# A change to a kernel

A Trainium2 kernel in raw Bass. Each change is traced through the code before it is run; then its result is given, and at the end why.

## The inputs

From the reference program:

~~~python
D_MODEL = 2048
BATCH = 1
SEQ = 256
DEPTH = 1
DEC_BATCH = 8
DEC_SEQ = 8
PAST_LEN = 2048
PAGE_SIZE = 128
HG_HEADS = 8
HG_DK = 128
HG_DV = 128
HG_WIDTH = HG_HEADS * HG_DV
HG_CHUNK = 64
DA_HEADS = 8
DA_DH = 64
DA_DV = 2 * DA_DH
DA_WIDTH = DA_HEADS * DA_DV
N_BUCKETS = 32
REL_MAX_DISTANCE = 128
Q_BLOCK = 128
D_FF = ((8 * D_MODEL // 3 + 255) // 256) * 256
RMS_EPS = 1e-6
NEG_INF = -1e30
_IN_SIZES = (HG_HEADS * HG_DK, HG_HEADS * HG_DK, HG_WIDTH, HG_WIDTH,
             2 * DA_HEADS * DA_DH, 2 * DA_HEADS * DA_DH, DA_WIDTH, D_MODEL, D_MODEL)
IN_SPLIT_POINTS = tuple(int(s) for s in np.cumsum(_IN_SIZES)[:-1])
N_IN = int(sum(_IN_SIZES))
kernel_name = 'hgrn2_diffattn_gated_hybrid_step'
_drawn_inputs = setup_inputs
def setup_inputs(seed: int = 0) -> dict:
    key = jax.random.key(seed)
    ks = jax.random.split(key, 26)
    n_pages = PAST_LEN // PAGE_SIZE
    n_used = DEC_BATCH * n_pages
    n_pool = n_used + max(1, n_used // 4)
    f32 = jnp.float32
    def nrm(k, shape, scale):
        return jax.random.normal(k, shape, f32) * scale
    def gain(k, shape):
        return 1.0 + 0.02 * jax.random.normal(k, shape, f32)
    page_table = jax.random.permutation(ks[5], n_pool)[:n_used].reshape(DEC_BATCH, n_pages).astype(jnp.int32)
    return {
        'x_prompt': nrm(ks[0], (BATCH, SEQ, D_MODEL), 1.0),
        'x_sample': nrm(ks[1], (DEC_BATCH, DEC_SEQ, D_MODEL), 1.0),
        'cache_k': nrm(ks[2], (DEPTH, n_pool, PAGE_SIZE, 2 * DA_HEADS, DA_DH), 1.0),
        'cache_v': nrm(ks[3], (DEPTH, n_pool, PAGE_SIZE, DA_HEADS, DA_DV), 1.0),
        'state_hgrn': nrm(ks[4], (DEPTH, DEC_BATCH, HG_HEADS, HG_DK, HG_DV), 0.5),
        'page_table': page_table,
        'norm_mix_pre': gain(ks[6], (DEPTH, D_MODEL)),
        'norm_mix_post': gain(ks[7], (DEPTH, D_MODEL)),
        'norm_ffn_pre': gain(ks[8], (DEPTH, D_MODEL)),
        'norm_ffn_post': gain(ks[9], (DEPTH, D_MODEL)),
        'w_in': nrm(ks[10], (DEPTH, D_MODEL, N_IN), D_MODEL ** -0.5),
        'hg_lb_logits': nrm(ks[11], (DEPTH + 1, HG_HEADS * HG_DK), 0.1),
        'hg_norm_w': gain(ks[12], (DEPTH, HG_DV)),
        'da_lambda_q1': nrm(ks[13], (DEPTH, DA_DH), 0.1),
        'da_lambda_k1': nrm(ks[14], (DEPTH, DA_DH), 0.1),
        'da_lambda_q2': nrm(ks[15], (DEPTH, DA_DH), 0.1),
        'da_lambda_k2': nrm(ks[16], (DEPTH, DA_DH), 0.1),
        'da_subln_w': gain(ks[17], (DEPTH, DA_DV)),
        'rel_bias_table': nrm(ks[18], (N_BUCKETS, 2 * DA_HEADS), 0.5),
        'w_branch_hg': nrm(ks[19], (DEPTH, HG_WIDTH, D_MODEL), HG_WIDTH ** -0.5),
        'w_branch_da': nrm(ks[20], (DEPTH, DA_WIDTH, D_MODEL), DA_WIDTH ** -0.5),
        'w_out': nrm(ks[21], (DEPTH, D_MODEL, D_MODEL), D_MODEL ** -0.5),
        'w_ffn_up': nrm(ks[22], (DEPTH, D_MODEL, 2 * D_FF), D_MODEL ** -0.5),
        'w_ffn_down': nrm(ks[23], (DEPTH, D_FF, D_MODEL), D_FF ** -0.5),
    }
def setup_inputs(seed=0):
    import zlib
    import numpy as np
    out = dict(_drawn_inputs(seed))
    spreads = {}
    factors = {'norm_mix_post': 3.429,
     'norm_ffn_pre': 3.44,
     'norm_ffn_post': 4.814,
     'hg_norm_w': 6.201,
     'da_subln_w': 4.38}
    for name, (base, spread) in spreads.items():
        noise = np.random.default_rng([zlib.crc32(name.encode()), seed]).standard_normal(out[name].shape)
        drawn = base * np.exp(spread * noise) if base else spread * noise
        out[name] = jnp.asarray(drawn.astype(out[name].dtype))
    for name, factor in factors.items():
        out[name] = (out[name] * factor).astype(out[name].dtype)
    return out
~~~

## The kernel

This version passes the check below. Parts that the changes do not touch are left out, as marked.

~~~python
from contextlib import ExitStack
import concourse.bass as bass
from concourse import mybir
ALU = mybir.AluOpType
ACT = mybir.ActivationFunctionType
AX_X = mybir.AxisListType.X
F32 = mybir.dt.float32
F32R = mybir.dt.float32r
I32 = mybir.dt.int32
P = 128
D_MODEL, D_FF = 2048, 5632
SEQ, NB, NQ = 256, 8, 8
T = SEQ + NB * NQ
HEADS, MAPS, DH, DV = 8, 16, 64, 128
PAGE, PAGES, POOL = 128, 16, 160
PAST = PAGE * PAGES
CHUNK, CHUNKS = 64, T // 64
# ... lines 18 to 66 left out
class Steps:
    def __init__(self, sem, names, lead=0):
        self.sem, self.names, self.lead, self.next = sem, names.split(), lead, 0
    def at(self, rnd, name):
        return len(self.names) * (rnd + self.lead) + self.names.index(name) + 1
    def begin(self):
        self.next = 0
    def done(self, ins, name):
        assert self.names[self.next] == name, (self.names[self.next], name)
        self.next += 1
        ins.then_inc(self.sem, 1)
    def last(self, rnd):
        return self.at(rnd, self.names[-1])
def build(nc, xT, ck, cv, st, pt, w_in, w_hg, w_da, w_out, w_up, w_dn, nrm, hgw, lbl, lamv,
          table, c_ident, c_scan, c_causal, c_own, c_pick, c_hot, c_coef,
          y_T, k_T, v_T, h_p, h_s):
    with ExitStack() as ctx:
        def sb(name, shape, dt=F32, where=None):
            return (where or ctx).enter_context(nc.sbuf_tensor(name, shape, dt))
        def sem(name):
            return ctx.enter_context(nc.semaphore(name))
        uT = nc.dram_tensor("uT", (N_U, P, T), F32, kind="Internal").ap()
        bias_rows = nc.dram_tensor("bias_rows", (MAPS, P, BIAS_L), F32, kind="Internal").ap()
        v_rows = nc.dram_tensor("v_rows", (NB * NQ, HEADS, DV), F32, kind="Internal").ap()
        w_hi = [sb(f"w_hi{j}", [P, 1024], F32R) for j in range(HALVES)]
        w_lo = [sb(f"w_lo{j}", [P, 1024], F32R) for j in range(HALVES)]
        ident = sb("ident", [P, P])
# ... lines 94 to 104 left out
        o_hg, o_da = o_all[:, 0:HEADS, :], o_all[:, HEADS:, :]
        stage = [sb(f"stage{j}", [P, 4, T]) for j in range(2)]
        ps = ctx.enter_context(nc.psum_tensor("ps", [P, 8, 512], F32))
# ... lines 108 to 117 left out
        lb_t = sb("lb_t", [P, 8, HEADS], F32, at_in)
# ... lines 119 to 123 left out
        v_all = sb("v_all", [NB * NQ, HEADS * DV], F32, at_x)
# ... lines 125 to 131 left out
        at_r = ExitStack()
        mq, mk, mv = (sb(n, [P, T], F32, at_r) for n in ("mq", "mk", "mv"))
        s0 = sb("s0", [P, NB, DV], F32, at_r)
        mb = sb("mb", [P, 2, 2 * P], F32, at_r)
        q_rows = sb("q_rows", [P, HEADS, 32], F32, at_r)
# ... lines 137 to 143 stand in the diff
        l_all = sb("l_all", [P, 2], F32, at_r)
        w_row = sb("w_row", [P, 1], F32, at_r)
        mx = sb("mx", [P, 4], F32, at_r)
        nmx = sb("nmx", [P, 4], F32, at_r)
        sm = sb("sm", [P, 4], F32, at_r)
        rc = sb("rc", [P, 4], F32, at_r)
        state = sb("state", [P, 2, DV], F32, at_r)
        s_mid = sb("s_mid", [P, DV], F32, at_r)
        q_pad = sb("q_pad", [P, 4, 3 * NQ], F32, at_r)
        i_smp = sb("i_smp", [P, 4, 2, 2 * NQ], F32, at_r)
        kd_smp = sb("kd_smp", [P, 4, 2, 2 * NQ], F32, at_r)
        s_all = sb("s_all", [P, PAST + NQ], F32, at_r)
        n_e = sb("n_e", [P, T], F32, at_r)
# ... lines 157 to 163 left out
        qg_all = sb("qg_all", [P, T + CHUNK], F32, at_h)
        qg = qg_all[:, 0:T]
        v_tok = sb("v_tok", [P, 2, P], F32, at_h)
        i_tok = sb("i_tok", [P, 3, DV], F32, at_h)
        kd_tok = sb("kd_tok", [P, 3, P], F32, at_h)
        i_own = sb("i_own", [P, NB // 2, DV], F32, at_h)
        s_at = sb("s_at", [P, 2, 3 * P], F32, at_h)
        pd2 = sb("pd2", [P, 3 * P], F32, at_h)
        pd = sb("pd", [P, 3 * P], F32, at_h)
        pdt = pd2.rearrange("p (c k) -> p c k", c=3)
        e_neg = pd2[:, 0:T]
# ... lines 175 to 184 stand in the diff
        n_rs, n_rs2 = n_sq[:, 0:T], n_sq[:, T:]
        sq_all = sb("sq_all", [P, T + SEQ], F32, at_mix)
        at_mix.close()
        at_r.close()
        at_in.close()
# ... lines 190 to 196 left out
        s_smp = sb("s_smp", [P, HEADS * NB * NQ], F32, at_branch)
# ... lines 198 to 200 left out
        br_hi = [x_hi[:, 0:HEADS, :], sb("br_hi1", [P, HEADS, T], F32R, at_branch)]
        br_lo = [x_hi[:, HEADS:, :], sb("br_lo1", [P, HEADS, T], F32R, at_branch)]
# ... lines 203 to 230 left out
        u_pe = Steps(sem("u_pe"), "bias ss")
        u_act = Steps(sem("u_act"), "h0 s0 h1 s1 h2 s2 h3 s3 h4 s4 h5 s5 h6 s6 lb_e lam_e h7 s7 root")
        u_vec = Steps(sem("u_vec"), "ones tab l0 l1 a1 l2 a2 l3 a3 l4 a4 l5 a5 lb_max lb_d lam_p lam_d l6 a6 l7 a7 sum bias_vec"
                      " lb_s lb_r lb omlb lam1 lam2 neg cf rs")
        copied = sem("copied")
        bias_stored = sem("bias_stored")
        new_v_turned, new_v_kept, new_v_stored = sem("new_v_turned"), sem("new_v_kept"), sem("new_v_stored")
# ... lines 238 to 244 stand in the diff
        h_pool = Steps(sem("h_pool"), "stored", 1)
        head_stored = sem("head_stored")
        page_used = sem("page_used")
        mix_landed = sem("mix_landed")
        v_n_landed = sem("v_n_landed")
        k_pe = Steps(sem("k_pe"), "new s0 s1 s2 s3", 1)
        k_pool = Steps(sem("k_pool"), "ss", 1)
        k_act = Steps(sem("k_act"), "q silu g0 g1 g2 g3 p sq rt rt_da", 1)
        k_vec = Steps(sem("k_vec"), "new silu m0 m1 m2 near m3 mx nmx r w rs on og rs_da da", 1)
        v_pe = Steps(sem("v_pe"), "pt pn new ot", 1)
        v_act = Steps(sem("v_act"), "p0 pn o ot", 1)
        v_vec = Steps(sem("v_vec"), "p1 o", 1)
        q_zero = sem("q_zero")
        d_pe = Steps(sem("d_pe"), "ss")
        d_act = Steps(sem("d_act"), "h6 hh sq rt dh0 dh1")
        d_vec = Steps(sem("d_vec"), "l6 hl r n dl0 dl1")
        b_act = Steps(sem("b_act"), "e0 e1 e2 e3 hi0 hi1")
        b_vec = Steps(sem("b_vec"), "yh0 yh1 yd0 sum0 lo0 yd1 sum1 lo1")
        gate_landed = [sem(f"gate_landed{b}") for b in range(4)]
        x_back = sem("x_back")
        m_act = Steps(sem("m_act"), "c0 c1 c2 c3 sq")
        m_vec = Steps(sem("m_vec"), "part sum", 1)
        e_pe = Steps(sem("e_pe"), "ss rs")
        l_act = Steps(sem("l_act"), "q0 c0 q1 c1 q2 c2 q3 c3")
        l_vec = Steps(sem("l_vec"), "s0 s1 s2")
        e_act = Steps(sem("e_act"), "rt ha rs h0 h1 sq0 h2 h3 sq1 h4 h5 sq2 h6 h7 sq3 rt2")
        e_vec = Steps(sem("e_vec"), "rs na xa n0 x0 la l0 n1 x1 n2 x2 l1 n3 x3 l2 n4 x4 l3 n5 x5 l4"
                      " t0 n6 x6 l5 n7 x7 l6 t1 l7 t2 t3 sum rs2")
        e_pe2 = Steps(sem("e_pe2"), "ss")
        f_act = Steps(sem("f_act"), "e")
        f_vec = Steps(sem("f_vec"), "g gs u act")
        down_done = sem("down_done")
        g_act = Steps(sem("g_act"), "c0 c1 c2 c3 c4 c5 c6 c7 q0 q1 w")
        g_vec = Steps(sem("g_vec"), "p0 s0 p1 s1")
        t_act = Steps(sem("t_act"), "q0 w0 q1 w1 q2 w2 q3 w3 q4 w4 q5 w5 q6 w6 q7 w7")
        t_vec = Steps(sem("t_vec"), "s0 s1 s2 s3 s4 s5 s6")
        y_pe = Steps(sem("y_pe"), "ss rs p0 p1 p2 p3 p4")
        y_act = Steps(sem("y_act"), "rt y0 y1 y2 y3 y4")
        y_vec = Steps(sem("y_vec"), "rs n0 n1 n2 n3 n4 m5 y5 m6 y6 m7 y7 m8 y8")
# ... lines 284 to 286 left out
        def w_granule(w, q, n):
            return w.rearrange("s q p n -> q s p n")[q][bass.ds(n, 1)].rearrange("a p n -> (a p) n")
# ... lines 289 to 292 left out
        def split_hi(act, r, slot, use, first=False):
# ... lines 294 to 296 left out
            act.activation(w_hi[slot % HALVES][:, :], raw[slot][:, :], ACT.Copy).then_inc(hi_ready, 1)
# ... lines 298 to 302 left out
        def first_hi(act, r, slot, use):
# ... lines 304 to 306 left out
            act.activation(w_hi[slot % HALVES][:, :], raw[slot][:, :], ACT.Copy).then_inc(hi_ready, 1)
# ... lines 308 to 313 left out
        def round_hi(act, r, kind, q):
# ... lines 315 to 317 left out
            act.activation(w_hi[q % HALVES][:, :], raw[ring_of(r).slot[kind, q]][:, :], ACT.Copy).then_inc(hi_ready, 1)
# ... lines 319 to 374 left out
        NT = [(0, P), (P, P), (2 * P, CHUNK)]
# ... lines 376 to 391 left out
        def token_roots(act, bank, at):
            act.activation(root[:, 0:2], ps[:, bank:bank + 2, at], ACT.Sqrt, scale=1.0 / D_MODEL, bias=eps_c[:, 0:1])
            return act.activation(root[0:CHUNK, 2:3], ps[0:CHUNK, bank, at + 1:at + 2], ACT.Sqrt, scale=1.0 / D_MODEL,
                                  bias=eps_c[0:CHUNK, 0:1])
        def spread_roots(pe, bank):
            for c, (t0, n) in enumerate(NT):
                ins = pe.matmul(ps[:, bank, t0:t0 + n], root[0:n, c:c + 1].broadcast_to([n, P]), ident[0:n, 0:n],
# ... lines 399 to 402 left out
                pe.matmul(ps[:, 7, 0:P], ones[:, :], ones[:, :], start=True, stop=True)
        def bank_ready(eng, s, m, r_end):
            if m < 3:
                eng.wait_ge(set_done, 3 * s + m + 1)
            else:
# ... lines 408 to 414 stand in the diff
            for m in range(2):
                skew = bass.AP(bias_rows.tensor, (2 * h + m) * (P * BIAS_L) + P - 1,
                               [[BIAS_L - 1, P], [1, 2 * P]])
                pool.dma_start(mb[:, m, :], skew).then_inc(head_landed, 16)
        def state_load(pool, h):
            pool.wait_ge(h_vec.sem, h_vec.at(h, "nmax"))
            pool.dma_start(s0[:, :, :], st.rearrange("b h p v -> h p b v")[
                bass.ds(h, 1)].rearrange("a p b v -> (a p) b v")).then_inc(s0_landed, 16)
        def read_set(dve, s, to, stored, bank=0):
# ... lines 424 to 431 left out
        def act_head(act, q, h):
            x = stage[0]
            if q == 1:
                h_act.begin()
                act.wait_ge(set_out, 4 * hg_set(h) + 2)
                act.wait_ge(h_pool.sem, h_pool.last(h - 1))
                h_act.done(act.activation(kin[:, :], x[:, 1, :], ACT.Sigmoid), "ef")
            if q == 2:
                act.wait_ge(h_pe.sem, h_pe.at(h, "vk"))
                h_act.done(act.activation(v_tok[:, :, :], ps[:, 6, 0:2 * P].rearrange("p (c d) -> p c d", c=2),
                                          ACT.Copy), "tok")
                act.wait_ge(h_vec.sem, h_vec.at(h, "kin"))
                h_act.done(act.activation(lg[:, :], fg[:, :], ACT.Ln), "lg")
            if q == 3:
# ... lines 446 to 448 left out
                h_act.done(act.activation(kd[:, :], lg[:, :], ACT.Exp), "eG")
# ... lines 450 to 455 left out
                h_act.done(ins, "p")
            if q == 4:
                act.wait_ge(h_pe.sem, h_pe.at(h, "i_t"))
                h_act.done(by_token(act, i_tok, 6, 2), "i_tok")
            if q == 5:
                act.wait_ge(h_pe.sem, h_pe.at(h, "kd_t"))
                h_act.done(by_token(act, kd_tok, 4, 3), "kd_tok")
            if q == 6:
                act.wait_ge(h_pe.sem, h_pe.at(h, "o_s0"))
                h_act.done(act.activation(i_tok[:, 2, :], ps[:, 6, 2 * P:3 * P], ACT.Copy), "i_smp")
                act.wait_ge(h_pe.sem, h_pe.at(h, "pd_t"))
                h_act.done(act.activation(pdt[:, :, :], ps[:, 5, 0:3 * P].rearrange("p (c d) -> p c d", c=3),
                                          ACT.Copy), "pdt")
            if q == 7:
                act.wait_ge(h_pe.sem, h_pe.at(h, "pv"))
                h_act.done(act.activation(o_da[:, bass.ds(h, 1), 0:SEQ].rearrange("p a t -> p (a t)"),
                                          ps[:, 6, 0:SEQ], ACT.Copy), "o_att")
        def by_token(act, dst, bank, blocks):
            return act.activation(dst[:, 0:blocks, :], ps[:, bank, 0:blocks * P].rearrange("p (c d) -> p c d", c=blocks),
                                  ACT.Copy)
        kg_smp = kg[:, KG_SMP:].rearrange("p (j s t) -> p j s t", j=4, s=2)
# ... lines 477 to 480 left out
        def vec_head(dve, q, h):
# ... lines 482 to 485 left out
            if q == 1:
                h_vec.begin()
                dve.wait_ge(set_out, 4 * hg_set(h) + 3)
                h_vec.done(dve.tensor_copy(i_smp[:, :, 1, :], by_four(x[:, 2, :])), "i_smp")
                dve.wait_ge(h_act.sem, h_act.at(h, "ef"))
                chain(dve.tensor_scalar(fg[:, :], kin[:, :], omlb[:, bass.ds(h, 1)], lb[:, bass.ds(h, 1)],
                                        ALU.mult, ALU.add), "fg")
                h_vec.done(dve.tensor_scalar(kin[:, :], fg[:, :], -1.0, 1.0, ALU.mult, ALU.add), "kin")
                dve.wait_ge(h_pe.sem, h_pe.at(h, "scores"))
# ... lines 495 to 506 left out
            if q == 2:
                dve.wait_ge(h_act.sem, h_act.at(h, "lg"))
                chain(dve.tensor_tensor_scan(G[:, :], scan_keep[:, :], lg[:, :], 0.0, ALU.mult, ALU.add), "G")
                for t0, k, n in ((0, SEQ // CHUNK, CHUNK), (SEQ, NB, NQ)):
# ... lines 511 to 514 left out
            if q == 3:
                dve.wait_ge(h_act.sem, h_act.at(h, "eG"))
                dve.tensor_tensor(qg[:, :], x[:, 0, :], eG[:, :], ALU.mult)
                four = kg[:, 0:6 * CHUNK].rearrange("p (b s t) -> p b s t", b=2, s=3)[:, :, 0:3:2, :]
                dve.tensor_tensor(four, by_chunks(e_neg), by_chunks(kin), ALU.mult)
                dve.tensor_tensor(kg_smp[:, :, 1, :], by_four(e_neg), by_four(kin), ALU.mult)
                dve.tensor_tensor(kd_smp[:, :, 1, :], by_four(kd), by_four(kin), ALU.mult)
                chain(dve.tensor_tensor(kd[:, 0:SEQ], kd[:, 0:SEQ], kin[:, 0:SEQ], ALU.mult), "qk")
                for c in (0, 2):
                    own_end, next_end = (eG[:, CHUNK * k + CHUNK - 1:CHUNK * k + CHUNK] for k in (c, c + 1))
                    at, pair = KG_AT[c], KG_PAIR[c + 1]
                    dve.tensor_scalar(kg[:, pair:pair + CHUNK], kg[:, at:at + CHUNK], own_end, None, ALU.mult)
                    now = slice(CHUNK * c, CHUNK * c + CHUNK)
                    dve.tensor_scalar(kd[:, now], kd[:, now], next_end, None, ALU.mult)
                dve.tensor_scalar(qg_all[:, T:], qg[:, 3 * CHUNK:SEQ], eG[:, 3 * CHUNK - 1:3 * CHUNK], None, ALU.mult)
                q_smp = qg[:, SEQ:T].rearrange("p (j g t) -> p j g t", g=2, t=NQ)
                q_at = q_pad[:, :, :]
                q_two = bass.AP(q_at.tensor, q_at.offset, [list(q_at.ap[0]), [3 * NQ, 4], [2 * NQ, 2], [1, NQ]])
                h_vec.done(dve.tensor_copy(q_two, q_smp), "qkd")
            if q == 4:
                dve.wait_ge(h_act.sem, h_act.at(h, "p"))
# ... lines 536 to 545 left out
            def new_state(b, bank):
                for k in range(4 * b, 4 * b + 4):
                    last = SEQ + NQ * k + NQ - 1
                    ins = dve.scalar_tensor_tensor(s0[:, k, :], s0[:, k, :], eG[:, last:last + 1],
                                                   ps[:, bank, k % 4 * DV:(k % 4 + 1) * DV], ALU.mult, ALU.add)
                return ins
            if q == 5:
                dve.wait_ge(h_pe.sem, h_pe.at(h, "a"))
                dve.sem_inc(passed, 1)
                h_vec.done(dve.copy_predicated(aT[:, :], causal[:, :], ps[:, 5, 0:T]), "aT")
            if q == 6:
                third, fourth = (eG[:, CHUNK * c + CHUNK - 1:CHUNK * c + CHUNK] for c in (2, 3))
                dve.wait_ge(h_pe.sem, h_pe.at(h, "ds"))
                chain(dve.tensor_copy(state[:, 0, :], ps[:, 4, 0:DV]), "st1")
                chain(dve.tensor_scalar(s_mid[:, :], state[:, 0, :], third, None, ALU.mult), "mid")
                h_vec.done(dve.scalar_tensor_tensor(state[:, 1, :], s_mid[:, :], fourth, ps[:, 4, DV:2 * DV],
                                                    ALU.mult, ALU.add), "st2")
                dve.wait_ge(h_act.sem, h_act.at(h, "i_smp"))
                h_vec.done(dve.tensor_tensor(
                    i_own[:, :, :], i_tok[:, 2:3, :].broadcast_to([P, NB // 2, DV]),
                    own[:, :].unsqueeze(2).broadcast_to([P, NB // 2, DV]), ALU.mult), "own")
            if q == 9:
                dve.wait_ge(h_pe.sem, h_pe.at(h, "o"))
                h_vec.done(dve.tensor_copy(o_hg[:, bass.ds(h, 1), :].rearrange("p a t -> p (a t)"),
                                           ps[:, 4, 0:T]), "o")
            if q == 10:
                dve.wait_ge(h_pe.sem, h_pe.at(h, "ds_s"))
                new_state(0, 6)
                h_vec.done(new_state(1, 5), "s_new")
        def pe_head(pe, q, h):
            x = stage[0]
            span = [slice(CHUNK * c, CHUNK * (c + 1)) for c in range(CHUNKS)]
            def to_tokens(src, samples, bank):
                pe.sem_inc(passed, 1)
                for j, tokens in enumerate((src[:, 0:P], src[:, P:SEQ], samples.rearrange("p j s t -> p (j s t)"))):
                    ins = pe.transpose(ps[:, bank, j * P:(j + 1) * P], tokens, ident[:, :])
                return ins
            if q == 0:
# ... lines 584 to 597 stand in the diff
                pe.wait_ge(h_act.sem, h_act.at(h, "tok"))
                h_pe.done(to_tokens(x[:, 2, :], i_smp[:, :, :, :], 6), "i_t")
# ... lines 600 to 609 stand in the diff
                for j in range(3):
                    ins = pe.transpose(ps[:, 5, j * P:(j + 1) * P], pd[:, j * P:(j + 1) * P], ident[:, :])
                h_pe.done(ins, "pd_t")
            if q == 7:
                pe.wait_ge(h_act.sem, h_act.at(h, "o_att"))
                pe.wait_ge(h_vec.sem, h_vec.at(h, "own"))
                for b in range(2):
                    t = slice(CHUNK * b, CHUNK * b + CHUNK)
                    ins = pe.matmul(ps[:, 6 - b, :], kd_tok[t, 2, :], i_own[t, :, :], start=True, stop=True)
# ... lines 619 to 634 stand in the diff
                pe.matmul(ps[:, 6, P:2 * P], v_tok[:, 0, :], pdt[:, 1, :], start=True, stop=False)
                h_pe.done(pe.matmul(ps[:, 6, P:2 * P], v_tok[:, 1, :], pdt[:, 2, :], start=False, stop=True), "pv")
                pe.wait_ge(h_vec.sem, h_vec.at(h, "st2"))
                pe.matmul(ps[:, 4, 0:P], i_tok[:, 0, :], aT[:, 0:P], start=True, stop=True)
                pe.matmul(ps[:, 4, P:SEQ], i_tok[:, 1, :], aT[:, P:SEQ], start=True, stop=False)
                third = qg_all[:, 2 * CHUNK:3 * CHUNK]
                later = bass.AP(third.tensor, third.offset, [list(third.ap[0]), [T - 2 * CHUNK, 2], [1, CHUNK]])
                pe.matmul(ps[:, 4, P:SEQ], state[:, 0, :], later, start=False, stop=True)
                h_pe.done(pe.matmul(ps[:, 4, SEQ:T], i_tok[:, 2, :], aT[:, SEQ:T], start=True, stop=True), "o")
        def store_set(pool, s, at, tile):
            pool.wait_ge(set_out, 4 * s + 4)
            pool.dma_start(uT[bass.ds(tile, 4)].rearrange("c p t -> p c t"), stage[at][:, :, :]).then_inc(u_stored, 16)
        HEAD_STORES = 16 * 2
        def pool_head(pool, h):
            one = bass.ds(h, 1)
            pool.wait_ge(h_vec.sem, h_vec.at(h, "s_new"))
            pool.sem_inc(passed, 1)
# ... lines 652 to 667 left out
        def sync_round(sp, r):
            ring, page_of = ring_of(r), {}
            for kind, q in ring.slot:
                slot = ring.slot[kind, q]
                if kind in "KV":
                    if kind == "K":
                        page_of[q] = sp.value_load(pages[0:1, bass.ds(r * PAGES + q, 1)], min_val=0, max_val=POOL - 1)
                    page = page_of[q]
                    src = (ck if kind == "K" else cv)[bass.ds(page, 1)].rearrange("a p n -> (a p) n")
# ... lines 677 to 681 left out
        def act_pages(act, r, what):
            if what == "q":
                k_act.begin()
                v_act.begin()
                act.wait_ge(mix_landed, MIX_LOADS)
                for m in range(2):
                    own = slice(DH * m, DH * m + DH)
                    act.activation(by_head(q_rows[own, :, :], NQ * m, 64, 48),
                                   q_all[own, :, bass.ds(NQ * r, NQ)].rearrange("p (j e) q -> p j e q", e=2),
                                   ACT.Copy, scale=SCALE)
                k_act.done(act.activation(k_own[:, :, :], k_all[:, :, bass.ds(NQ * r, NQ)], ACT.Copy), "q")
# ... lines 693 to 702 left out
            elif what == "sq":
                act.wait_ge(h_vec.sem, h_vec.at(r, "o"))
                act.activation(n_rs, o_hg[:, bass.ds(r, 1), :].rearrange("p a t -> p (a t)"), ACT.Square)
                k_act.done(act.activation(n_rs2, o_da[:, bass.ds(r, 1), 0:SEQ].rearrange("p a t -> p (a t)"),
                                          ACT.Square), "sq")
            elif what == "rt":
                act.wait_ge(k_pool.sem, k_pool.at(r, "ss"))
                k_act.done(act.activation(n_rs, sq_all[:, 0:T], ACT.Sqrt, scale=1.0 / DV, bias=eps_c[:, 0:1]), "rt")
                k_act.done(act.activation(n_rs2, sq_all[:, T:], ACT.Sqrt, scale=1.0 / DV,
# ... lines 712 to 714 left out
                k_act.done(act.activation(n_e[:, :], stage[0][:, 3, :], ACT.Sigmoid), "silu")
            elif what == "p0":
                act.wait_ge(v_pe.sem, v_pe.at(r, "pt"))
                v_act.done(act.activation(p_keys[:, 0:8, :], ps[:, 6:8, :].rearrange("p b n -> p (b n)").rearrange(
# ... lines 719 to 725 stand in the diff
                v_act.done(act.activation(o_rows[:, :], ps[:, 6, 0:2 * DV], ACT.Copy, scale=w_row[:, 0:1]), "o")
            else:
                act.wait_ge(v_pe.sem, v_pe.at(r, "ot"))
                v_act.done(act.activation(o_second[:, :, :].rearrange("p (j e) q -> p j e q", e=2),
                                          by_head(ps[:, 6, 2 * DV:4 * DV], NQ, 32, DV + 16), ACT.Copy), "ot")
        def vec_pages(dve, r, what):
# ... lines 732 to 734 left out
            o = o_hg[:, bass.ds(r, 1), :].rearrange("p a t -> p (a t)")
            o2 = o_da[:, bass.ds(r, 1), 0:SEQ].rearrange("p a t -> p (a t)")
            if what == "new":
                k_vec.begin()
                v_vec.begin()
# ... lines 740 to 771 left out
            else:
                dve.wait_ge(v_act.sem, v_act.at(r, "ot"))
                v_vec.done(dve.tensor_tensor(
                    o_da[:, :, bass.ds(SEQ + NQ * r, NQ)].rearrange("p (j e) q -> p j e q", e=2),
                    o_second[:, :, :].rearrange("p (j e) q -> p j e q", e=2),
                    by_head(ps[:, 6, 2 * DV:4 * DV], 0, 32, DV + 16), ALU.add), "o")
        def new_scores(pe, r):
            k_pe.begin()
            v_pe.begin()
# ... lines 781 to 787 left out
        def scores(pe, r, g):
# ... lines 789 to 801 left out
        def turn(pe, r):
            pe.wait_ge(k_act.sem, k_act.at(r, "p"))
            pe.wait_ge(h_vec.sem, h_vec.last(r))
            for t in range(PAGES):
                ins = pe.transpose(ps[:, (6, 7, 4, 5)[t // 4], t % 4 * P:(t % 4 + 1) * P],
                                   s_all[:, t * PAGE:(t + 1) * PAGE], ident[:, :])
            v_pe.done(ins, "pt")
        def turn_new(pe, r):
            pe.wait_ge(v_act.sem, v_act.at(r, "p0"))
            v_pe.done(pe.transpose(ps[0:NQ, 7, 0:P], s_all[:, PAST:], ident[:, :]), "pn")
        def values(pe, r, g):
            for p in range(QUAD * g, QUAD * g + QUAD):
                if p == PAGES // 2:
                    pe.wait_ge(v_vec.sem, v_vec.at(r, "p1"))
                if p == PAGES - 1:
                    pe.wait_ge(v_act.sem, v_act.at(r, "pn"))
# ... lines 818 to 820 left out
                for j in range(4):
                    ins = pe.matmul(ps[32 * j:32 * j + 32, 6, 0:2 * DV], p_keys[:, p, 32 * j:32 * j + 32],
                                    raw[slot][:, 2 * DV * j:2 * DV * (j + 1)], start=p == 0, stop=False)
                ins.then_inc(page_used, 1)
        def new_values(pe, r):
            for j in range(4):
                ins = pe.matmul(ps[32 * j:32 * j + 32, 6, 0:2 * DV], p_new[:, 32 * j:32 * j + 32],
                                v_new[:, 2 * DV * j:2 * DV * (j + 1)], start=False, stop=True)
            v_pe.done(ins, "new")
        def turn_back(pe, r):
            pe.wait_ge(v_act.sem, v_act.at(r, "o"))
# ... lines 832 to 941 left out
        def pe_gates(pe, r):
            for q in range(8):
# ... lines 944 to 947 left out
                if q in (1, 3, 5):
                    scores(pe, r, q // 2)
                pe_behind(pe, q, r)
        def pe_round(pe, r):
# ... lines 952 to 955 left out
            scores(pe, r, 3)
# ... lines 957 to 972 left out
        def pe_last(pe):
            r = LAST
            pe_gates(pe, r)
            scores(pe, r, 3)
# ... lines 977 to 988 left out
        def pool_round(pool, r):
            state_load(pool, r)
            if not isinstance(r, int):
                head_loads(pool, r + 1)
            store_set(pool, gate_set(r), 1, GATE + 4 * r)
# ... lines 994 to 1000 stand in the diff
            pool.sem_inc(passed, 1)
            k_pool.done(pool.partition_all_reduce(sq_all[:, :], n_sq[:, :], channels=P, reduce_op=bass.bass_isa.ReduceOp.add), "ss")
            pool.wait_ge(head_stored, HEAD_STORES * (r + 1))
            pool.sem_inc(h_pool.sem, 1)
        MIX_LOADS = 16 * 4
        BLOCKS = D_MODEL // 512
# ... lines 1007 to 1015 left out
        def act_gate_in(act, i, b):
            if b == 0:
                b_act.begin()
            act.wait_ge(gate_landed[b], 16 * i + 16)
            b_act.done(act.activation(G4[b], G4[b], ACT.Sigmoid), f"e{b}")
        def act_merged(act, i, e):
            j = 4 * (2 * i + e)
            act.wait_ge(b_vec.sem, b_vec.at(i, f"sum{e}"))
            b_act.done(act.activation(in_halves(m_hi[:, j:j + 4, :]), by_parity(G4[e]), ACT.Copy), f"hi{e}")
        def act_pair(act, i):
            for k in range(8 if i == 0 else 0, 16):
# ... lines 1027 to 1031 left out
                if i == 0 and k == 8:
                    act_gate_in(act, 0, 0)
                    for b in range(2):
                        act.wait_ge(d_vec.sem, d_vec.at(0, "n"))
                        d_act.done(act.activation(in_halves(br_hi[1][:, half[b], :]), by_parity(o_da[:, half[b], :]), ACT.Copy,
# ... lines 1037 to 1043 left out
        def act_samples(act):
            act.wait_ge(v_vec.sem, v_vec.at(NB - 1, "o"))
            d_act.done(act.activation(s_smp.rearrange("p (h t) -> p h t", h=HEADS), o_da[:, :, SEQ:], ACT.Square), "sq")
            for k in (6, 7):
                branch_hi(act, 0, k)
            act.wait_ge(d_pe.sem, d_pe.at(0, "ss"))
            d_act.done(act.activation(s_smp.rearrange("p (b t) -> p b t", b=4), ps[:, 0:4, T:T + P], ACT.Sqrt,
                                      scale=1.0 / DV, bias=eps_c[:, 0:1]), "rt")
# ... lines 1052 to 1065 left out
        def vec_pair(dve, i):
            for k in range(8 if i == 0 else 0, 16):
# ... lines 1068 to 1072 left out
                if k == (5 if i else 8):
                    b_vec.begin()
# ... lines 1075 to 1091 left out
        def vec_samples(dve):
# ... lines 1093 to 1097 left out
            d_vec.done(dve.scalar_tensor_tensor(
                o_da[:, :, SEQ:], o_da[:, :, SEQ:], hg_w[:, 1:2], s_smp.rearrange("p (h t) -> p h t", h=HEADS),
# ... lines 1100 to 1149 left out
        def act_set_out(act, s):
            m_act.begin()
            for m in range(4):
                bank_ready(act, SETS_IN + s, m, R_OUT + 8 * s + 8)
                act.sem_inc(passed, 1)
# ... lines 1155 to 1158 left out
            act.sem_inc(passed, 1)
# ... lines 1160 to 1217 left out
        def act_hidden(act, j, at=0):
# ... lines 1219 to 1226 left out
        def e_act_root(act):
            act.wait_ge(e_pe2.sem, e_pe2.at(0, "ss"))
# ... lines 1229 to 1233 left out
        def vec_hidden(dve, j, at=0):
# ... lines 1235 to 1400 left out
        def act_rest(act):
# ... lines 1402 to 1410 left out
            act.wait_ge(e_pe.sem, e_pe.at(0, "ss"))
# ... lines 1412 to 1437 left out
            def granule(pas, k, r, slot, use, q):
# ... lines 1439 to 1444 left out
                act.activation(w_hi[slot % HALVES][:, :], raw[slot][:, :], ACT.Copy).then_inc(hi_ready, 1)
# ... lines 1446 to 1453 left out
            act.wait_ge(y_pe.sem, y_pe.at(0, "ss"))
# ... lines 1455 to 1462 left out
        def vec_rest(dve):
# ... lines 1464 to 1466 left out
            dve.sem_inc(m_vec.sem, len(m_vec.names))
# ... lines 1468 to 1652 left out
        def _(act):
            for steps in (h_act, k_act, v_act):
                act.sem_inc(steps.sem, len(steps.names))
            act.wait_ge(u_vec.sem, u_vec.at(0, "ones"))
            act.activation(lam_s[:, 6:7], eps_c[:, 0:1], ACT.Copy)
            act.wait_ge(gain_landed, 16)
            for q in range(8):
                act.wait_ge(x_landed[q], 16)
                for g in (2 * q, 2 * q + 1):
                    ins = act.activation(in_halves(x_hi[:, g, :]), by_parity(x_raw[:, g, :]), ACT.Copy, scale=nrm_w[:, 0, g:g + 1])
# ... lines 1663 to 1674 left out
            act.wait_ge(u_pe.sem, u_pe.at(0, "ss"))
# ... lines 1676 to 1682 left out
            for n in range(SETS_U - 1, FIRST):
# ... lines 1684 to 1686 left out
                act.activation(v_all[:, 512 * v:512 * v + 512], ps[0:NB * NQ, 4 + v, :], ACT.Copy).then_inc(new_v_kept, 1)
# ... lines 1688 to 1695 left out
        def _(dve):
# ... lines 1697 to 1699 left out
            for steps in (h_vec, k_vec, v_vec):
                dve.sem_inc(steps.sem, len(steps.names))
# ... lines 1702 to 1736 left out
            u_vec.done(dve.tensor_tensor(x_sum[:, :], x_sq[0][:, 0, :], x_sq[0][:, 1, :], ALU.add), "sum")
            dve.wait_ge(u_pe.sem, u_pe.at(0, "bias"))
            u_vec.done(dve.tensor_copy(bias_vec[:, :], ps[0:MAPS, 6, 0:BIAS_L]), "bias_vec")
            lower_bounds_end()
            for q in range(AHEAD):
# ... lines 1742 to 1748 stand in the diff
                for q in range(first, 8):
                    if q == max(first, 2):
                        read_set(dve, n - 1, at, n, bank)
                    split_lo(dve, 8 * n + q, q)
# ... lines 1753 to 1764 left out
        def _(pe):
            for steps in (h_pe, k_pe, v_pe):
                pe.sem_inc(steps.sem, len(steps.names))
            def plain(n, v=None):
                for q in range(8):
                    in_products(pe, 8 * n + q, q, lambda m: pe.wait_ge(set_out, 4 * n + m - 3))
                    if q == 3 and v is not None:
                        pe.wait_ge(set_out, 4 * n)
                        for m in range(4):
                            ins = pe.transpose(ps[0:NB * NQ, 4 + v, m * P:(m + 1) * P], stage[v][:, m, SEQ:T], ident[:, :])
# ... lines 1775 to 1784 left out
            u_pe.done(pe.matmul(ps[:, 7, 0:T], ones[:, :], x_sum[:, :], start=True, stop=True), "ss")
# ... lines 1786 to 1798 left out
            pe.wait_ge(new_v_kept, 2)
            with pe.Fori(0, LAST) as r:
                pe_round(pe, r)
            pe_last(pe)
            pe_rest(pe)
        @block.gpsimd
        def _(pool):
            pool.sem_inc(h_pool.sem, 1)
            pool.sem_inc(k_pool.sem, 1)
            pool.sem_inc(stage_free, 2)
            pool.wait_ge(x_landed[2], 16)
            for dst, src in ((lb_t[:, 0:2, :], lbl), (lam_in[:], lamv.broadcast_to([P, 4, DH])), (coef[:], c_coef),
                             (ident[:], c_ident), (hot[:], c_hot), (tab[0:32, :], table), (scan_keep[:], c_scan),
                             (causal[:], c_causal), (own[:], c_own), (aT[:], c_pick), (hg_w[:], hgw), (pages[:], pt)):
                pool.dma_start(dst, src).then_inc(const_landed, 16)
            for n in range(SETS_U):
                store_set(pool, n, n % 2, 4 * n)
# ... lines 1816 to 1819 left out
                pool.sem_inc(stage_free, 1)
# ... lines 1821 to 1828 left out
            pool.dma_start(v_rows.rearrange("t h d -> t (h d)"), v_all[:, :]).then_inc(new_v_stored, 16)
# ... lines 1830 to 1843 left out
def kernel(**inputs):
# ... lines 1845 to 1855 left out
    both = [t.reshape(2, HEADS, DH).transpose(1, 0, 2).reshape(-1) for t in (dq, dk)]
    hg = np.stack([t.reshape(HEADS, P) for t in (hq, hf, hi, ho)], 1).reshape(-1)
    gate = np.stack([t.reshape(4, 512) for t in (gh, gd)], 1).reshape(-1)
    turns = np.stack([gate.reshape(NB, 512), np.roll(hg.reshape(HEADS, 512), -1, 0)], 1).reshape(-1)[:-512]
    columns = np.concatenate(both + [dv, hg[:512], turns])
    scan = np.ones((P, T), np.float32)
    scan[:, 0:SEQ:CHUNK] = 0
    scan[:, SEQ::NQ] = 0
    i = np.arange(CHUNK)
# ... lines 1865 to 1876 left out
    for t in range(CHUNK):
# ... lines 1878 to 1882 left out
    arrays = {
        "xT": np.concatenate([a["x_prompt"][0], a["x_sample"].reshape(NB * NQ, D_MODEL)]).T.reshape(KT, P, T),
        "ck": a["cache_k"][0].reshape(POOL, PAGE, 2, HEADS, DH).transpose(0, 2, 4, 3, 1).reshape(POOL, P, HEADS * PAGE),
        "cv": a["cache_v"][0].reshape(POOL, PAGE, HEADS * DV),
# ... lines 1887 to 1894 left out
        "table": a["rel_bias_table"].reshape(32, 2, HEADS).transpose(0, 2, 1).reshape(32, MAPS),
# ... lines 1896 to 1900 left out
    outs = {"y_T": (KT, P, T), "k_T": (HEADS, P, T), "v_T": (HEADS, DV, T), "h_p": (HEADS, P, DV),
            "h_s": (NB, HEADS, P, DV)}
# ... lines 1903 to 1909 left out
    k = r["k_T"].reshape(HEADS, 2, DH, T).transpose(3, 1, 0, 2).reshape(T, MAPS, DH)
    v = r["v_T"].reshape(HEADS, DV, T).transpose(2, 0, 1)
# ... lines 1912 to 1915 left out
~~~

## The check

Each version is built for the chip and then run in the instruction-level simulator with its race detector on. The run must end, and the outputs must be finite and agree with the reference within bounds. A version can fail by a data race, a semaphore race, a deadlock, NaN or inf, wrong values, a read of memory that it has not written, or a refusal by the build. The simulator fills memory that was never written with NaN and refuses most reads of bytes that still belong to an earlier tile.

## Change 1, to the kernel above

~~~diff
--- before.py
+++ after.py
@@ -137,7 +137,7 @@
         q_all = sb("q_all", [P, HEADS, NB * NQ], F32, at_r)
         k_all = sb("k_all", [P, HEADS, NB * NQ], F32, at_r)
         k_own = sb("k_own", [P, HEADS, NQ], F32, at_r)
-        p_new = sb("p_new", [NQ, P], F32, at_r)
+        p_new = sb("p_new", [P, P], F32, at_r)
         near = sb("near", [P, NEAR], F32, at_r)
         far = sb("far", [P, 2], F32, at_r)
         mxk = sb("mxk", [P, 6], F32, at_r)
@@ -175,10 +175,11 @@
         kg = sb("kg", [P, 4 * P], F32, at_h)
         KG_AT = {0: 0, 1: 128, 2: 192, 3: 320}
         KG_PAIR, KG_SMP = {1: 64, 3: 256}, 384
+        KG_FROM = {0: 0, 1: 64, 2: 192, 3: 256}
         at_h.close()
         at_mix = ExitStack()
         p_keys = sb("p_keys", [P, PAGES, P], F32, at_mix)
-        v_new = sb("v_new", [NQ, HEADS * DV], F32, at_mix)
+        v_new = sb("v_new", [P, HEADS * DV], F32, at_mix)
         o_rows = sb("o_rows", [P, 2 * DV], F32, at_mix)
         o_second = sb("o_second", [P, HEADS, NQ], F32, at_mix)
         n_sq = sb("n_sq", [P, T + SEQ], F32, at_mix)
@@ -238,7 +239,7 @@
         head_landed = sem("head_landed")
         HEAD_LOADS = 16 * 5
         s0_landed = sem("s0_landed")
-        h_pe = Steps(sem("h_pe"), "scores vk i_t kd_t a ds o_s0 pd_t pv o ds_s", 1)
+        h_pe = Steps(sem("h_pe"), "vk scores i_t kd_t a o_s0 ds pd_t pv o ds_s", 1)
         h_act = Steps(sem("h_act"), "ef tok lg eG p i_tok kd_tok i_smp pdt o_att", 1)
         h_vec = Steps(sem("h_vec"), "i_smp fg kin s max nmax G Gd qk qkd rc rcl pd2 pd aT st1 mid st2 own o s_new", 1)
         passed = sem("passed")
@@ -408,7 +409,7 @@
                 eng.wait_ge(granule_used, r_end)
         CONSTS = 16 * 12
         def head_loads(pool, h):
-            pool.wait_ge(h_pe.sem, h_pe.at(h - 1, "vk"))
+            pool.wait_ge(h_pe.sem, h_pe.at(h - 1, "scores"))
             pool.wait_ge(h_vec.sem, h_vec.at(h - 1, "nmax"))
             for dst, tile in ((mq, DQT), (mk, DKT), (mv, DVT)):
                 pool.dma_start(dst[:, :], uT[bass.ds(tile + h, 1)].rearrange("a p t -> (a p) t")).then_inc(head_landed, 16)
@@ -584,14 +585,14 @@
                 h_pe.begin()
                 pe.wait_ge(head_landed, HEAD_LOADS * (h + 1))
                 pe.wait_ge(v_vec.sem, v_vec.last(h - 1))
+                for j in range(2):
+                    ins = pe.transpose(ps[:, 6, j * P:(j + 1) * P], mv[:, j * P:(j + 1) * P], ident[:, :])
+                h_pe.done(ins, "vk")
                 for m in range(2):
                     own_q, own_k = mq[DH * m:DH * m + DH, :], mk[DH * m:DH * m + DH, :]
                     pe.matmul(ps[:, 4 + m, 0:P], own_q[:, 0:P], own_k[:, 0:P], start=True, stop=True)
                     ins = pe.matmul(ps[:, 4 + m, P:3 * P], own_q[:, P:SEQ], own_k[:, 0:SEQ], start=True, stop=True)
                 h_pe.done(ins, "scores")
-                for j in range(2):
-                    ins = pe.transpose(ps[:, 6, j * P:(j + 1) * P], mv[:, j * P:(j + 1) * P], ident[:, :])
-                h_pe.done(ins, "vk")
             if q == 1:
                 pe.wait_ge(set_out, 4 * hg_set(h) + 3)
                 pe.wait_ge(h_vec.sem, h_vec.at(h, "i_smp"))
@@ -600,10 +601,8 @@
             if q == 3:
                 pe.wait_ge(h_vec.sem, h_vec.at(h, "qkd"))
                 h_pe.done(to_tokens(kd, kd_smp[:, :, :, :], 4), "kd_t")
-                for c in (0, 2):
-                    pe.matmul(ps[0:CHUNK, 5, span[c]], kg[:, KG_AT[c]:KG_AT[c] + CHUNK], qg[:, span[c]], start=True, stop=True)
-                for c in (1, 3):
-                    pe.matmul(ps[:, 5, span[c]], kg[:, KG_PAIR[c]:KG_PAIR[c] + P], qg[:, span[c]], start=True, stop=True)
+                for c in range(4):
+                    pe.matmul(ps[:, 5, span[c]], kg[:, KG_FROM[c]:KG_FROM[c] + P], qg[:, span[c]], start=True, stop=True)
                 h_pe.done(pe.matmul(ps[:, 5, SEQ:T], kg[:, KG_SMP:KG_SMP + P], qg[:, SEQ:T], start=True, stop=True), "a")
             if q == 5:
                 pe.wait_ge(h_vec.sem, h_vec.at(h, "aT"))
@@ -619,16 +618,18 @@
                 h_pe.done(ins, "ds_s")
         def pe_behind(pe, q, h):
             if q == 3:
-                pe.wait_ge(h_act.sem, h_act.at(h, "kd_tok"))
-                for k in range(2):
-                    ins = pe.matmul(ps[:, 4, k * DV:(k + 1) * DV], kd_tok[:, k, :], i_tok[:, k, :], start=True, stop=True)
-                h_pe.done(ins, "ds")
                 pe.wait_ge(s0_landed, 16 * h + 16)
+                pe.wait_ge(h_act.sem, h_act.at(h, "i_tok"))
+                pe.sem_inc(passed, 1)
                 for g in range(2):
                     for j in range(4):
                         ins = pe.matmul(ps[32 * j:32 * j + 16, 6, 2 * P:3 * P], q_pad[:, j, NQ * g:NQ * g + 16],
                                         s0[:, 2 * j + g, :], start=g == 0, stop=g == 1)
                 h_pe.done(ins, "o_s0")
+                pe.wait_ge(h_act.sem, h_act.at(h, "kd_tok"))
+                for k in range(2):
+                    ins = pe.matmul(ps[:, 4, k * DV:(k + 1) * DV], kd_tok[:, k, :], i_tok[:, k, :], start=True, stop=True)
+                h_pe.done(ins, "ds")
             if q == 5:
                 pe.wait_ge(h_act.sem, h_act.at(h, "pdt"))
                 pe.matmul(ps[:, 6, 0:P], v_tok[:, 0, :], pdt[:, 0, :], start=True, stop=True)
@@ -719,7 +720,7 @@
                     "p (c k) -> p c k", c=8), ACT.Copy), "p0")
             elif what == "pn":
                 act.wait_ge(v_pe.sem, v_pe.at(r, "pn"))
-                v_act.done(act.activation(p_new[:, :], ps[0:NQ, 7, 0:P], ACT.Copy), "pn")
+                v_act.done(act.activation(p_new[0:NQ, :], ps[0:NQ, 7, 0:P], ACT.Copy), "pn")
             elif what == "o":
                 act.wait_ge(v_pe.sem, v_pe.at(r, "new"))
                 act.wait_ge(k_vec.sem, k_vec.at(r, "w"))
@@ -994,7 +995,7 @@
             pool_head(pool, r)
             pool.wait_ge(u_stored, 16 * (SETS_U + 1) + 16 * r)
             pool.sem_inc(stage_free, 1)
-            pool.dma_start(v_new[:, :], v_rows.rearrange("(b q) h d -> b q (h d)", q=NQ)[
+            pool.dma_start(v_new[0:NQ, :], v_rows.rearrange("(b q) h d -> b q (h d)", q=NQ)[
                 bass.ds(r, 1)].rearrange("a q d -> (a q) d")).then_inc(v_n_landed, 16)
             k_pool.begin()
             pool.wait_ge(k_act.sem, k_act.at(r, "sq"))
@@ -1742,7 +1743,7 @@
                 split_lo(dve, 8 + q, q)
             dve.wait_ge(u_act.sem, u_act.at(0, "root"))
             chain(dve.reciprocal(rs_all[:, :], rs_all[:, :]), "rs")
-            for padded in (q_pad[:, :, :], i_smp[:, :, 0, :], kd_smp[:, :, 0, :], kg_smp[:, :, 0, :]):
+            for padded in (p_new[:, :], q_pad[:, :, :], i_smp[:, :, 0, :], kd_smp[:, :, 0, :], kg_smp[:, :, 0, :]):
                 dve.memset(padded, 0.0)
             dve.memset(q_rows[:, :, :], 0.0).then_inc(q_zero, 1)
             def set_lo(n, at, first=0, bank=0):
~~~

### Trace

1. The hunks, in order.
 - `p_new` goes from `[NQ, P]` to `[P, P]`: 512 bytes per partition both times, in `at_r`.
 - `KG_FROM` is added. `v_new` goes from 8 rows to `P`: 4096 bytes per partition both times, in `at_mix`.
 - `h_pe` names: `vk` before `scores`, `o_s0` before `ds`. There are still 11.
 - `head_loads` waits for `scores` instead of `vk`.
 - `pe_head` q 0: the `mv` transposes (bank 6) come before the score matmuls (banks 4, 5).
 - `pe_head` q 3: four matmuls with 128 columns of `kg` into bank 5.
 - `pe_behind` q 3: `o_s0` (bank 6) before `ds` (bank 4), with a new wait for `i_tok` and an inc of `passed`.
 - The `pn` copy and the `v_new` load name rows `0:NQ`.
 - The DVE memset loop gains `p_new`.

2. Step counts. `at` gives 11*(h+1)+index+1. Head 0 has `vk` at 12 and `scores` at 13; head 3 has 45 and 46; head 7 has 89 and 90. Calls are made as vk, scores, i_t, kd_t, a, o_s0, ds, pd_t, and the name string has the same order, so the assert in `done` holds. The initial `sem_inc` is 11, so `at(-1,"scores")` = 2 is already met. Only PE steps this counter, and PE completes its matmuls in order.

3. Can a load overwrite `mq`, `mk` or `mv` too early? `head_loads(pool, h + 1)` waits for `scores` of h, now the later of the two steps. `mv` was read by the transposes before it, `mq` and `mk` by the matmuls before it. That is exactly why the wait was renamed; it covers all three.

4. Is bank 6 free for the earlier `vk`? `pe.wait_ge(v_vec.sem, v_vec.last(h - 1))` stands ahead of both blocks. The last `v_vec` step is the one that reads `ps[:, 6, 2 * DV:4 * DV]`. The ACT `tok` copy waits for `vk` and reads bank 6 while PE writes banks 4 and 5: different banks. DVE's softmax waits for `scores`. No collision arises.

5. The `kg` windows. `four` fills columns 0, 128, 192 and 320 (64 each). The loop over c in (0, 2) fills 64..127 and 256..319 with scaled copies.
 - c=0: 0..127, chunk 0 then its scaled copy.
 - c=1: 64..191, scaled chunk 0 then chunk 1, as before.
 - c=2: 192..319, chunk 2 then its scaled copy.
 - c=3: 256..383, as before.
All columns are written before `qkd`, for which PE waits.

6. Does the extra output of c=0 and c=2 matter? It lands on partitions 64..127 of bank 5, columns 0..63 and 128..191. `copy_predicated(aT, causal, ps[:, 5, 0:T])` already named those bytes, and they held earlier values of the bank. `aT[:, 0:P]` has always entered a K=128 matmul, so for correct causality the mask must be false there, or old score bytes would have reached the output. The new values are finite products, dropped by the same mask. Each `start=True` clears bits but not data, as the Trainium skill says of PSUM, so neighbouring spans survive. The old c=1 matmul already wrote all partitions of bank 5, so earlier readers had to be ordered against this bank anyway.

7. `o_s0` before `kd_tok`. Is bank 6 still being read? `i_tok` is the ACT copy of bank 6 blocks 0 and 1, and the new wait `h_act.at(h, "i_tok")` closes it. `q_pad` is covered by the `qkd` wait at q 3, `s0` by `s0_landed`. ACT may still be copying `kd_tok` out of bank 4, another bank. `g == 0` starts and `g == 1` adds on the same columns of each quadrant, unchanged.

8. `ds` writes bank 4 after `kd_tok`, which read bank 4. DVE `st1` waits for `ds`. ACT `i_smp` waits for `o_s0` and writes `i_tok[:, 2, :]` while `ds` may read blocks 0 and 1: disjoint bytes. ACT reads bank 6 while PE writes bank 4. PE's next bank 6 write follows the `pdt` wait, and ACT issues `i_smp` before `pdt`. Is there a cycle? The `i_tok` copy needs only `i_t`, done at q 1, and `kd_tok` needs only `kd_t`, done before this block. No cycle. `passed` is only incremented in the printed lines.

9. `new_values` now contracts 128 rows: `p_new[:, 32j:32j+32]` with `v_new[:, ...]`. Rows 0..7 are the ACT copy and the DMA. Rows 8..127 of `p_new` come from the memset; the ACT copy touches `0:NQ` only, so the zeros stay through all 8 rounds.

10. Who writes `v_new` rows 8..127? Nobody under that name. `at_mix` opens where `at_h` closed; `p_keys` takes 8192 bytes, so `v_new` covers 8192..12287 of that region. `at_h` has lines 157-163 left out, then `qg_all` 1536, `v_tok` 1024, `i_tok` 1536, `kd_tok` 1536, `i_own` 2048. If the left-out part holds about six T-wide tensors (7680 bytes), the window meets `qg_all`, `v_tok`, `i_tok` and part of `kd_tok`. Each is written in full on 128 partitions by head r: `qg` plus `qg_all[:, T:]`, `tok`, `i_tok` plus `i_smp`, `kd_tok`. These are finite, so zero times them is zero. A different offset by a few tensors meets others that are also fully written.

11. Is that stale read ordered? Its writers are head steps, and `turn` waits for `h_vec.last(r)`, whose chain passes through the ACT copies. The next head's writers write partitions 0..7 along with the rest, so they already had to be ordered against the old `v_new` read. Widening the rows adds no new writer.

12. Does the `p_new` memset hit live early data, or does a later write undo it? Offsets in `at_r`: `mq`/`mk`/`mv` to 3840, `s0` to 7936, `mb` to 9984, `q_rows` to 11008, `q_all` and `k_all` to 15104, `k_own` to 15360, then `p_new` 15360..15871. `q_rows` below and `q_pad` above are memset at the same moment. The one printed later writer in `at_x` is `v_all`, 4096 bytes on 64 rows; its offset depends on left-out lines. Were it over `p_new`, rows 8..63 would lose their zeros. The printed lines do not place it there. Visibility of the memset follows `q_zero`, as for the other padded buffers, and `pn` comes many DVE steps later.

13. Weighing. The reorderings are each guarded by a renamed or added wait, and the wider score matmuls fall under the mask. The riskiest access is the read of `v_new` rows 8..127, closed by the zero rows from `dve.memset(padded, 0.0)` on `p_new` and by the fully written head tensors beneath. The remaining doubt is the left-out placement of `v_all` and of the first `at_h` tensors. The forecast is a pass; wrong values or NaN from those rows would be the alternative.

Verdict before the run: it passes the check (chance of passing: 77 in 100).

### Result

The version read memory that it had not written, or went out of bounds.

~~~text
RuntimeError: Attempt to read data for sbuf tensor v_new (id: 88) accessed memory that's potentially conflicting with
  - i_tok (line 85, 
~~~

## Trying a fix

The message names a read of `v_new` (id 88) on bytes that conflict with `i_tok`; the "line 85" belongs to `i_tok`, and the rest is cut. `v_new` now has P rows, and `new_values` contracts all of them, but the load fills only `v_new[0:NQ, :]`. In the region shared by `at_h` and `at_mix`, rows 8..127 still hold what head r left in `i_tok`. Zero rows in `p_new` do not make that read legal. The slip is the widened `v_new` declaration without a writer for the other 120 rows; `p_new` did get its memset. A repair must write `v_new` on all rows every round, because each head takes the bytes back, and before the load of rows 0..7. The Pool queue issues that load after its head waits, so a whole-tile memset fits there, with a wait before the DMA.

~~~diff
--- before.py
+++ after.py
@@ -249,4 +249,5 @@
         mix_landed = sem("mix_landed")
         v_n_landed = sem("v_n_landed")
+        v_cleared = sem("v_cleared")
         k_pe = Steps(sem("k_pe"), "new s0 s1 s2 s3", 1)
         k_pool = Steps(sem("k_pool"), "ss", 1)
@@ -996,4 +997,6 @@
             pool.wait_ge(u_stored, 16 * (SETS_U + 1) + 16 * r)
             pool.sem_inc(stage_free, 1)
+            pool.memset(v_new[:, :], 0.0).then_inc(v_cleared, 1)
+            pool.wait_ge(v_cleared, r + 1)
             pool.dma_start(v_new[0:NQ, :], v_rows.rearrange("(b q) h d -> b q (h d)", q=NQ)[
                 bass.ds(r, 1)].rearrange("a q d -> (a q) d")).then_inc(v_n_landed, 16)
~~~

All 128 rows of `v_new` are written each round, then rows 0..7 are loaded, and `v_n_landed` keeps its 16 per round. The memset follows the `s_new` wait, hence the last PE reads of the head. `kg` starts at least 13824 bytes into `at_h`, beyond the window's end at 12288, so its zero pads survive. Remaining risks are one more semaphore and a left-out overlap of `v_all` with `p_new`; a pass is likelier. Chance of passing: 77 in 100.

The patched version passed the check.

The run confirms that a whole-tile memset of `v_new` in each round, waited for before the load, clears the refusal; the patched version was not run on a chip. The patch cures the fault and keeps the contraction over 128 rows. The load now waits for the memset on the Pool queue. The try said that a repair must write all rows of `v_new` every round; that holds only while `v_new` keeps 128 contracted rows in bytes that the heads reuse. A return of `p_new` and `v_new` to `NQ` rows, or bytes for `v_new` that no other tensor takes and one memset of them, would also remove the read of `i_tok` bytes; neither was run. The overlap of `v_all` with `p_new`, which the forecast guessed from left-out lines, did not show in the run.

## Why change 1 failed

The rule that decides the case is in the check's own text: the simulator refuses most reads of bytes that still belong to an earlier tile, and this read of `v_new` is among them. Before the change, `v_new` had only the `NQ` rows that its load fills, so `new_values` read no row without a writer of its own.

The memset of `v_new` also removes a dependence on leftovers.

On a chip. With `p_new` rows 8 to 127 zero, finite leftovers would add nothing on a chip. The printed writers make `i_tok` finite, but the placement of the other tensors under the window is partly left out, so harm on a chip is not settled; it was not run.

The trace in hindsight. Step 10 went wrong. It asked who writes `v_new` rows 8..127, answered "Nobody under that name", named `i_tok` among the tensors beneath, and then closed with "These are finite, so zero times them is zero." It put arithmetic in place of the stated rule on earlier tiles. Step 13 repeated the error by calling the read closed by "fully written head tensors beneath".

Step 11 concluded that widening "adds no new writer"; true, but the lack of a writer was the fault. The patched version keeps the reordered steps, the wider `kg` windows of step 5 and the mask of step 6, and passes.

To carry over. When a matmul operand is widened to more rows in a tensor that reuses closed tensors' bytes, check that every added row is written under the new name after the earlier tensor's last write and before the read, and again in each round of a loop in which the earlier tensor takes the bytes back; a zero in the other factor does not excuse it.
